# A change to a kernel

A Trainium2 kernel in raw Bass. Each change is traced through the code before it is run; then its result is given, and at the end why.

## The inputs

From the reference program:

~~~python
D_MODEL = 1024
BATCH = 1
SEQ = 512
DEPTH = 2
DEC_BATCH = 8
DEC_SEQ = 1
PAST_LEN = 4096
PAGE_SIZE = 128
N_META = 16
N_MIXERS = 2
N_RET_LAYERS = (DEPTH + 1) // 2
N_CONV_LAYERS = DEPTH // 2
RET_HEADS = 4
RET_DK = D_MODEL // RET_HEADS
RET_DV = 2 * RET_DK
RET_VDIM = RET_HEADS * RET_DV
RET_IN = 2 * D_MODEL + 2 * RET_VDIM
RET_CHUNK = 128
ROPE_BASE = 10000.0
CONV_DIM = D_MODEL
CONV_WIDTH = 3
D_FF = 2816
FFN_CONV_WIDTH = 3
NORM_EPS = 1e-6
GN_EPS = 1e-6
kernel_name = "retnet_shortconv_convffn_decoder_step"
_drawn_inputs = setup_inputs
def setup_inputs(seed: int = 0) -> dict:
    key = jax.random.key(seed)
    ks = jax.random.split(key, 20)
    nrm = jax.random.normal
    f32 = jnp.float32
    return {
        "x_prompt": nrm(ks[0], (BATCH, SEQ, D_MODEL), f32),
        "x_sample": nrm(ks[1], (DEC_BATCH, DEC_SEQ, D_MODEL), f32),
        "state_ret": 0.05 * nrm(ks[2], (N_RET_LAYERS, DEC_BATCH, RET_HEADS, RET_DK, RET_DV), f32),
        "state_conv": nrm(ks[3], (N_CONV_LAYERS, DEC_BATCH, CONV_WIDTH - 1, CONV_DIM), f32),
        "state_ffn": nrm(ks[4], (DEPTH, DEC_BATCH, FFN_CONV_WIDTH - 1, D_FF), f32),
        "meta_tokens": nrm(ks[5], (N_META, D_MODEL), f32),
        "norm_mix": 1.0 + 0.05 * nrm(ks[6], (DEPTH, D_MODEL), f32),
        "norm_ffn": 1.0 + 0.05 * nrm(ks[7], (DEPTH, D_MODEL), f32),
        "norm_final": 1.0 + 0.05 * nrm(ks[8], (D_MODEL,), f32),
        "w_ret_in": nrm(ks[9], (N_RET_LAYERS, D_MODEL, RET_IN), f32) * D_MODEL ** -0.5,
        "w_ret_out": nrm(ks[10], (N_RET_LAYERS, RET_VDIM, D_MODEL), f32) * RET_VDIM ** -0.5,
        "w_sc_in": nrm(ks[11], (N_CONV_LAYERS, D_MODEL, 3 * CONV_DIM), f32) * D_MODEL ** -0.5,
        "w_sc_conv": nrm(ks[12], (N_CONV_LAYERS, CONV_WIDTH, CONV_DIM), f32) * CONV_WIDTH ** -0.5,
        "w_sc_out": nrm(ks[13], (N_CONV_LAYERS, CONV_DIM, D_MODEL), f32) * CONV_DIM ** -0.5,
        "w_ffn_in": nrm(ks[14], (DEPTH, D_MODEL, 2 * D_FF), f32) * D_MODEL ** -0.5,
        "w_ffn_conv": nrm(ks[15], (DEPTH, FFN_CONV_WIDTH, D_FF), f32) * FFN_CONV_WIDTH ** -0.5,
        "b_ffn_conv": 0.02 * nrm(ks[16], (DEPTH, D_FF), f32),
        "w_ffn_out": nrm(ks[17], (DEPTH, D_FF, D_MODEL), f32) * D_FF ** -0.5,
    }
def setup_inputs(seed=0):
    import zlib
    import numpy as np
    out = dict(_drawn_inputs(seed))
    spreads = {}
    factors = {'b_ffn_conv': 3.849}
    for name, (base, spread) in spreads.items():
        noise = np.random.default_rng([zlib.crc32(name.encode()), seed]).standard_normal(out[name].shape)
        drawn = base * np.exp(spread * noise) if base else spread * noise
        out[name] = __import__('jax').numpy.asarray(drawn.astype(out[name].dtype))
    for name, factor in factors.items():
        out[name] = (out[name] * factor).astype(out[name].dtype)
    return out
~~~

## The kernel

This version passes the check below. Parts that the changes do not touch are left out, as marked.

~~~python
from contextlib import ExitStack
import numpy as np
import concourse.bass as bass
from concourse import mybir
F32 = mybir.dt.float32
F32R = mybir.dt.float32r
ACT = mybir.ActivationFunctionType
ALU = mybir.AluOpType
P = 128
D = 1024
KD = D // P
N_META, SEQ, NB = 16, 512, 8
TP = N_META + SEQ
T = TP + NB
HEADS, DK, DV = 4, 256, 512
VDIM = HEADS * DV
DFF = 2816
JF = DFF // P
PAST = 4096
EPS = 1e-6
BLK = [(128 * j, min(128, TP - 128 * j)) for j in range(5)]
CUT = 256
PCOL = [0, 256, 384, 656, 800]
PTOT = 824
N_LATE = TP - CUT
DEC_Q, DEC_ROW = N_LATE, 2 * N_LATE
DEC_STATE, DEC_TAIL, DEC_ALL = DEC_ROW + 5, DEC_ROW + 6, DEC_ROW + 30
TILE = 32
C_RET = 10
C_FFN = (10, 14)
N_RET = T - C_RET
N_SC = T - 12
UNIT = 1024
NR, NS = 2, 4
U_HEAD = 16
U_FFN_IN = [HEADS * U_HEAD, HEADS * U_HEAD + 44 + 22 + 24 + 8]
U_FFN_OUT = [u + 44 for u in U_FFN_IN]
U_SC_IN = U_FFN_OUT[0] + 22
U_SC_OUT = U_SC_IN + 24
U_ALL = U_FFN_OUT[1] + 22
X_SETUP = 0
PAIR_A, PAIR_B = (1, 2), (0, 3)
PAIRS = (PAIR_A, PAIR_B)
INNER = (1, 2, 3, 1)
DOWN = PAIR_A + PAIR_B
XW_RET = X_SETUP + 8 * HEADS
XW_FFN = [XW_RET + 8, XW_RET + 24]
XW_SC = XW_RET + 16
N_CONST = 9
QL_ZERO = N_CONST + 2
Z_AT = (2, 4, 7, 8)
SEED = 3
FIN_A = (0, 256)
FIN_B = (256, 520)
FIN_SQ = (0, 1, 3, 4)
FIN_STAT = (6, 1, 7)
FIN_ROWS_DVE = (1, 3, 4, 5)
FIN_ROWS_ACT = (1, 1, 2, 3)
FF_CONV, FF_BIAS, FF_ROWS = 32, 38, 40
D_MIX, D_FFN, D_FINAL, D_CONV, D_STATE, D_ROWS = 0, 2, 4, 5, 8, 24
def build(nc, io):
    ctx = ExitStack()
    def sem(name):
        return ctx.enter_context(nc.semaphore(name))
    def sb(name, shape, dt=F32, scope=ctx):
        return scope.enter_context(nc.sbuf_tensor(name, shape, dt))
    with ctx:
        X = sb("x_res", [P, KD, T])
        with ExitStack() as s0:
            YT = sb("y_t", [P, KD, 520], scope=s0)
        HH = sb("h_hi", [P, KD * T + P], F32R)
        HL = sb("h_lo", [P, KD * T + P], F32R)
        RAW = sb("w_raw", [P, NR, UNIT])
        WH = sb("w_hi", [P, NS, UNIT], F32R)
        WL = sb("w_lo", [P, NS, UNIT], F32R)
        TMP = sb("tmp", [P, 5, T])
        R = sb("rms", [P, T])
        RN = sb("rms_rows", [P, 5])
        CF = sb("ffn_consts", [P, JF, FF_ROWS])
        CD = sb("model_consts", [P, KD, D_ROWS])
        GF = [sb(f"ffn_last{l}", [P, 10, JF]) for l in range(2)]
        GC = sb("conv_last", [P, 10, KD])
        IDENT = sb("ident", [P, P])
        MEAN_D = sb("mean_d", [P, P])
        MEAN_V = sb("mean_v", [P, P])
        EPST = sb("eps", [P, 1])
        HT = sb("h_tail", [P, KD, TILE])
        SEEDT = sb("seed", [P, 8])
        MIX = sb("mix_gain", [P, KD])
        SEL = sb("row_sum", [P, NB])
        KM = TMP[:].rearrange("p a n -> p (a n)")[:, 0:2 * DV]
        KV = TMP[:].rearrange("p a n -> p (a n)")[:, 2 * T:2 * T + 2 * DV]
        VT = TMP[:, 4, 0:P]
        PS = ctx.enter_context(nc.psum_tensor("ps", [P, 8, 512], F32))
        VSCR = nc.dram_tensor("v_scratch", (NB, DV), F32, kind="Internal").ap()
        with ExitStack() as s1:
            SQ = sb("x_squares", [P, KD, T], scope=s1)
        with ExitStack() as s2:
            with ExitStack() as s3:
                VB = sb("v_bcast", [P, NB, DV], scope=s3)
            ZRH = sb("ret_z_hi", [P, 4, N_RET], F32R, scope=s2)
            ZRL = sb("ret_z_lo", [P, 4, N_RET], F32R, scope=s2)
            S = sb("states", [P, NB, 2 * DV], scope=s2)
            O = sb("q_k_or_out", [P, 4, T], scope=s2)
            Q, K = O[:, 0:2, :], O[:, 2:4, :]
            V = sb("v_rows", [P, 5, DV], scope=s2)
            KN = sb("k_rows", [P, 5, DK], scope=s2)
            G = sb("gate", [P, 4 * N_RET], scope=s2)
            PR = sb("scores", [P, PTOT], scope=s2)
            OS = sb("dec_out_rows", [P, DV], scope=s2)
            QG = sb("dec_q", [P, 2, NB], scope=s2)
            QM = sb("dec_q_spread", [P, 2, 96], scope=s2)
            KD8 = sb("dec_k", [P, 2, NB], scope=s2)
            DEC = sb("decay", [P, DEC_ALL], scope=s2)
            QL = sb("late_q_decayed", [P, 2, N_LATE + NB], scope=s2)
            COS = sb("cos_r", [P, T], scope=s2)
            SIN = sb("sin_r", [P, T], scope=s2)
        with ExitStack() as s4:
            ZH = sb("z_hi", [P, JF, N_SC], F32R, scope=s4)
            ZL = sb("z_lo", [P, JF, N_SC], F32R, scope=s4)
        with ExitStack() as s5:
            YN = sb("y_rows", [P, 4, D], scope=s5)
            YS = sb("y_samples", [P, KD, NB], scope=s5)
# ... lines 124 to 131 left out
        vb_in = [sem(f"vb_in{half}") for half in range(2)]
        head_stored, rows_seen = sem("head_stored"), sem("rows_seen")
        const_ready = sem("const_ready")
        unit_done = sem("unit_done")
        mix_in = sem("mix_in")
        part_in = [sem(f"first_part_in{n}") for n in range(2)]
        part_hi, part_lo = sem("first_part_hi"), sem("first_part_lo")
        qk_scaled = sem("qk_scaled")
        h_tail, tail_read, v_tail = sem("h_tail"), sem("v_tail_raw_read"), sem("v_tail")
        v_acc = sem("v_block_done")
        stat_done, rows_stat = sem("stat_done"), sem("rows_stat")
        score_done, knat_done, kv_done = sem("score_done"), sem("knat_done"), sem("kv_done")
        mid_done, mid_ready, ql_ready = sem("mid_kv_done"), sem("mid_kv_ready"), sem("late_q_ready")
        inner_done, samp_done, ot_done = sem("inner_done"), sem("samp_done"), sem("ot_done")
        gstat_done, gate2_done = sem("gstat_done"), sem("gate2_done")
        down_done = sem("down_done")
        hi_ready = sem("hi_ready")
        h_hi, h_sq, rstd, rows_rstd = sem("h_hi_ready"), sem("h_sq"), sem("rstd"), sem("rows_rstd")
        v_ready, kn_ready, kv_ready = sem("v_ready"), sem("kn_ready"), sem("kv_ready")
        samp_kv, o_ready, os_ready = sem("samp_kv"), sem("o_ready"), sem("os_ready")
        o_sq, g_std, g_silu, z_hi = sem("o_sq"), sem("g_std"), sem("g_silu"), sem("ret_z_hi_ready")
        conv_some, ff_silu, ff_hi = sem("conv_some"), sem("ff_silu"), sem("ff_hi")
        warm, y_ready = sem("warm"), sem("y_ready")
        lo_ready = sem("lo_ready")
        x_written, prep_step, cr_ready = sem("x_written"), sem("prep_step"), sem("cos_r_ready")
# ... lines 157 to 169 left out
        def spans(w):
            w0 = w + (-w) % 4
            at = 0 if w0 == w else 512 - w0
            return ((0, at, w0), (1, 0, 2 * w - w0))
        def halves(ap, a=2):
            if a == 2 and spans(ap.shape[-1] // 2)[0][1]:
                return ap
            return ap.rearrange("p (a n) -> p a n", a=a)
        def slot(s, w):
            at = spans(w)[0][1]
            if at:
                return PS[:].rearrange("p b n -> p (b n)")[:, 1024 * s + at:1024 * s + at + 2 * w]
            return PS[:, 2 * s:2 * s + 2, 0:w]
        def h_cols(t, k, c, n):
            return t[:, k * T + c:k * T + c + n]
# ... lines 185 to 187 left out
        def _(pool):
            pool.memset(IDENT[:], 0.0).then_inc(const_ready, 1)
            pool.memset(MEAN_D[:], 1.0 / D).then_inc(const_ready, 1)
            pool.memset(MEAN_V[:], 1.0 / DV).then_inc(const_ready, 1)
            pool.memset(EPST[:], EPS).then_inc(const_ready, 1)
            pool.memset(HH[:, KD * T:].bitcast(F32), 0.0).then_inc(const_ready, 1)
            pool.memset(HL[:, KD * T:].bitcast(F32), 0.0).then_inc(const_ready, 1)
            pool.memset(HT[:], 0.0).then_inc(const_ready, 1)
            pool.memset(TMP[:, 3, 0:NB], 0.0).then_inc(const_ready, 1)
            pool.wait_ge(const_ready, 1)
            pool.affine_select(out=IDENT[:], in_=IDENT[:], compare_op=ALU.not_equal, fill=1.0, base=0,
                               pattern=[[-1, P]], channel_multiplier=1).then_inc(const_ready, 1)
            pool.memset(SEEDT[:, 0:1], 0.0).then_inc(unit_done, NS)
            pool.memset(SEEDT[:, 1:2], 0.0).then_inc(hi_ready, NR)
            pool.memset(SEEDT[:, 2:3], 0.0).then_inc(lo_ready, NR)
            pool.memset(SEEDT[:, 3:4], 0.0).then_inc(up_read, SEED)
            pool.memset(SEEDT[:, 4:5], 0.0).then_inc(sc_read, SEED)
            pool.memset(QM[:], 0.0).then_inc(const_ready, 1)
            pool.memset(QL[:, :, N_LATE:], 0.0).then_inc(const_ready, 1)
            pool.wait_ge(ys_out, 1)
            pool.dma_start(io["y_sample"], YS[:].rearrange("p k b -> p (k b)")).then_inc(ys_sent, 16)
        @block.sync
        def _(sp):
            def load(c, m=0, i=0):
                need = m * i + (c + 1)
                sp.wait_ge(hi_ready, need)
                sp.wait_ge(lo_ready, need)
                if c == U_SC_IN + 4:
                    sp.sem_inc(head_stored, 1)
                src = w_all[bass.ds(m * i + c, 1)].rearrange("o p n -> (o p) n")
                sp.dma_start(RAW[:, c % NR, :], src).then_inc(raw_in[c % NR], 16)
            def in_heads(h, n):
                if 6 <= n <= 9:
                    sp.wait_ge(tail_read, 4 * h + (n - 5))
                load(n, U_HEAD, h)
            def x_tile(k):
                sp.dma_start(X[:, k, :], io["x_all"][:, k, :]).then_inc(x_in[k], 16)
# ... lines 225 to 241 left out
            def head(h, first):
# ... lines 243 to 246 left out
                else:
                    sp.wait_ge(s_upd, NB * h)
                sp.dma_start(DEC[:], io["decay"][h]).then_inc(dec_in, 16)
                for b in range(NB):
                    if not first:
# ... lines 252 to 255 left out
                for n in range(7, 11):
                    in_heads(h, n)
                sp.wait_ge(v_tail, 4 * h + 4)
                sp.dma_start(VSCR, V[16:24, 4, :]).then_inc(v_sent, 16)
                sp.wait_ge(v_sent, 16 * h + 16)
# ... lines 261 to 277 left out
            def ffn_units(l):
                with sp.Fori(0, JF // 2) as i:
                    for n in range(4):
                        load(U_FFN_IN[l] + n, 4, i)
                for n in range(22):
                    load(U_FFN_OUT[l] + n)
                    if n == 4:
                        sp.wait_ge(gf_kept, JF * (l + 1))
                        sp.dma_start(io["ffn_last"][l], GF[l][:].rearrange("p t j -> p (t j)")).then_inc(sent, 16)
# ... lines 287 to 303 left out
        def _(pe):
            mm = pe.matmul
            def three(s, w, lhs, xh, xl, first, last):
                wh, wl = lhs
                for n, (a, b) in enumerate(((wh, xh), (wh, xl), (wl, xh))):
                    lo = 0
                    for half, at, n_col in spans(w):
                        out = mm(PS[:, 2 * s + half, at:at + n_col], a, b[:, lo:lo + n_col],
                                 start=first and n == 0, stop=last and n == 2)
                        lo += n_col
                return out
            def unit_ready(c, m=0, i=0):
                pe.wait_ge(lo_ready, m * i + (NR + c + 1))
            def lhs_pair(c, kk, e):
                lo = kk * 256 + e * P
                return WH[:, c % NS, lo:lo + P], WL[:, c % NS, lo:lo + P]
            def pair_of_k(c0, slots, c, w, m=0, i=0, h_ready=None, between=None):
                for half in range(2):
# ... lines 322 to 331 left out
                    out.then_inc(unit_done, 1)
            def statistic(s, ones, src, w):
                lo = 0
                for half, at, n_col in spans(w):
                    out = mm(PS[:, 2 * s + half, at:at + n_col], ones[:], src[:, lo:lo + n_col], start=True, stop=True)
                    lo += n_col
                return out
            def norm_statistic(norm, x_all, n):
                pe.wait_ge(ss_sum, 7 * (norm + 1))
                pe.wait_ge(x_written, x_all)
                statistic(3, MEAN_D, TMP[:, 2, 0:n], n // 2).then_inc(stat_done, 1)
            def first_qk():
                pe.wait_ge(const_ready, 2)
                for _ in range(10):
                    mm(PS[:, 7, 0:P], MEAN_D[:], MEAN_D[:], start=True, stop=True)
                pe.wait_ge(const_ready, N_CONST)
                for k in range(KD):
                    if k < 2:
# ... lines 350 to 369 left out
            def head(h, first, last):
# ... lines 371 to 377 left out
                def v_tail_part(n):
                    for kk in range(2):
                        k = 2 * (n - 4) + kk
                        for c in range(4):
                            out = mm(PS[TILE * c:TILE * c + TILE, 0, 0:P], HT[:, k, :], RAW[:, n % NR, kk * DV + c * P:kk * DV + c * P + P],
                                     start=k == 0, stop=k == KD - 1)
                    out.then_inc(tail_read, 1)
# ... lines 385 to 410 left out
                for j, (m0, mn) in enumerate(BLK):
# ... lines 412 to 414 left out
                    if j in (3, 4):
                        out.then_inc(knat_done, 1)
                where = [(2, 0), (4, 0), (5, 0), (0, 0), (0, 144)]
                for j, (m0, mn) in enumerate(BLK):
                    if j == 0:
                        pe.wait_ge(v_ready, 3 * h + 2)
                        pe.wait_ge(v_some, 2 * h + 1)
                    elif j == 1:
                        pe.wait_ge(v_ready, 3 * h + 3)
                    elif j == 2:
                        pe.wait_ge(v_some, 2 * h + 2)
                    for e in range(2):
                        bank, at = where[j]
                        rows, m1 = (24, T) if j == 4 else (mn, CUT if j < 2 else TP)
                        out = mm(PS[0:rows, bank, at:at + m1 - m0], K[:, e, m0:m0 + rows], Q[:, e, m0:m1], start=e == 0, stop=e == 1)
                    if j in (0, 2, 4):
                        out.then_inc(score_done, 1)
                pe.wait_ge(kn_ready, 5 * h + 5)
                pe.wait_ge(v_tail, 4 * h + 4)
                for js in ((0, 1), (2, 3, 4)):
                    for e in range(2):
                        if js[0] == 2:
                            pe.wait_ge(mid_ready, 2 * h + e + 1)
                        for j in js:
                            mn = BLK[j][1]
                            out = mm(PS[:, 6 + e, :], KN[0:mn, j, e * P:(e + 1) * P], V[0:mn, j, :], start=j in (0, 2), stop=j in (1, 4))
                        if js[0] == 0:
                            out.then_inc(mid_done, 1)
                out.then_inc(kv_done, 1)
                pe.wait_ge(qm_ready, 3 * h + 3)
                for b0 in (0, 4):
                    for c in range(4):
                        pe.wait_ge(s_in[b0 + c], 16 * h + 16)
                    for e in range(2):
                        for c in range(4):
                            at = (b0 + c) * NB
                            out = mm(PS[TILE * c:TILE * c + TILE, 1, :], QM[:, e, at:at + TILE], S[:, b0 + c, e * DV:(e + 1) * DV],
                                     start=b0 == 0 and e == 0, stop=b0 == 4 and e == 1)
                out.then_inc(samp_done, 1)
                pe.wait_ge(p_ready, 5 * h + 5)
                pe.wait_ge(ql_ready, 2 * h + 2)
                pe.wait_ge(const_ready, QL_ZERO)
                for dt in range(4):
                    if dt == 2:
# ... lines 459 to 477 left out
                for dt in range(4):
                    row = mm(PS[:, 0, dt * NB:(dt + 1) * NB], OS[:, dt * P:(dt + 1) * P], SEL[:],
                             start=True, stop=True)
                row.then_inc(ot_done, 1)
                def gate_part(u, slots, kk, e):
                    k = 4 * (u % 2) + kk
                    return three(slots[e], N_RET // 2, lhs_pair(u, kk, e), h_cols(HH, k, C_RET, N_RET),
                                 h_cols(HL, k, C_RET, N_RET), k == 0, k == KD - 1)
# ... lines 486 to 539 left out
                def body(i, first):
                    if first:
                        pe.wait_ge(x_written, x_all - 2)
                        pair_of_k(c0, PAIR_A, u0, w, h_ready=8 * norm, between=lambda: norm_statistic(norm, x_all, n_in))
                        pe.wait_ge(rstd, norm + 1)
                    else:
                        pe.wait_ge(up_read, 2 * i + (JF * l + SEED))
                        pair_of_k(c0, PAIR_A, u0, w, 4, i)
                        pe.wait_ge(gate_read, 2 * i + JF * l)
                    pair_of_k(c0 + 2, PAIR_B, u0 + 2, wo, 4, i)
# ... lines 550 to 553 left out
                def down(t, c, j, kk, only=None):
                    at = kk * 512 + t * P
                    wh, wl = WH[:, c % NS, at:at + P], WL[:, c % NS, at:at + P]
                    for q, (a, z) in enumerate(((wh, ZH), (wh, ZL), (wl, ZH))):
                        lo = 0
                        for half, to, n_col in parts:
                            if only in (None, half):
                                out = mm(PS[:, 2 * DOWN[t] + half, to:to + n_col], a, z[:, j, lo:lo + n_col],
                                         start=j == 0 and q == 0, stop=j == JF - 1 and q == 2)
                            lo += n_col
                    return out
# ... lines 565 to 588 left out
            def final(down):
                def finish(half):
                    for t in range(4):
                        for v in (9, 10):
                            if half == 0 and t == 0:
                                unit_ready(U_FFN_OUT[1] + 11 + v)
                            for kk in range(2):
                                out = down(t, U_FFN_OUT[1] + 11 + v, 2 * v + kk, kk, half)
                        out.then_inc(fin_acc, 1)
                        yield t
                def row_squares(tile, half, first=False, last=False):
                    for b in (2 * half, 2 * half + 1):
                        out = mm(PS[:, FIN_STAT[half], 300 + b:301 + b], TMP[:, tile, b * P:b * P + P], MEAN_D[:, 0:1],
                                 start=first and b == 2 * half, stop=last and b == 2 * half + 1)
                    return out
                def sample_squares(tile, first=False, last=False):
                    return mm(PS[:, FIN_STAT[2], 308:316], MEAN_D[:], TMP[:, tile, SEQ:SEQ + NB], start=first, stop=last)
                def y_rows(bank, b, ks):
                    for k in ks:
                        out = pe.transpose(PS[:, bank, (k % 4) * P:(k % 4 + 1) * P], YT[:, k, b * P:b * P + P], IDENT[:])
                    out.then_inc(fin_t, 1)
# ... lines 610 to 630 left out
                pe.wait_ge(fin_sq, 8)
                row_squares(FIN_SQ[3], 1, last=True).then_inc(fin_stat, 1)
                pe.wait_ge(fin_root, 1)
                y_rows(6, 1, range(4, 8))
# ... lines 635 to 638 left out
                sample_squares(FIN_SQ[2])
                sample_squares(FIN_SQ[3], last=True).then_inc(fin_stat, 1)
                pe.wait_ge(fin_y, 8)
                y_rows(3, 2, range(4, 8))
# ... lines 643 to 683 left out
        def _(act):
# ... lines 685 to 688 left out
            def split_hi(c, m=0, i=0):
                act.wait_ge(unit_done, m * i + (c + 1))
                rounds = c // NR + 1
                act.wait_ge(raw_in[c % NR], (16 * m // NR) * i + 16 * rounds)
                fn(WH[:, c % NS, :], RAW[:, c % NR, :], ACT.Copy).then_inc(hi_ready, 1)
            def norm_tile(k, norm, c, n, g):
                if g is not None:
                    fn(h_cols(HH, k, c, n), X[:, k, c:c + n], ACT.Copy, scale=CD[:, k, g:g + 1]).then_inc(h_hi, 1)
                else:
                    fn(YT[:, k, :], X[:, k, c:c + n], ACT.Copy, scale=CD[:, k, D_FINAL:D_FINAL + 1]).then_inc(y_ready, 1)
                if k >= 2:
                    act.wait_ge(ss_sum, 7 * norm + k - 1)
                fn(TMP[:, k % 2, 0:n], X[:, k, c:c + n], ACT.Square).then_inc(h_sq, 1)
            def root(s, w, dst, done):
                fn(dst, slot(s, w), ACT.Sqrt, bias=EPST[:]).then_inc(done, 1)
            act.wait_ge(const_ready, N_CONST)
            fn(SEEDT[:, 7:8], EPST[:], ACT.Square).then_inc(warm, 1)
            def first_part(n):
                act.wait_ge(part_in[n], 16)
                fn(WH[:, 0, 256 * n:256 * n + 256], RAW[:, 0, 256 * n:256 * n + 256], ACT.Copy).then_inc(part_hi, 1)
            def round_x(k):
                act.wait_ge(x_in[k], 16)
                fn(h_cols(HH, k, 0, T), X[:, k, :], ACT.Copy, scale=MIX[:, k:k + 1]).then_inc(h_hi, 1)
            def square_x(k):
                fn(SQ[:, k, :], X[:, k, :], ACT.Square).then_inc(h_sq, 1)
# ... lines 714 to 719 left out
            act.wait_ge(raw_in[0], 16)
            fn(WH[:, 0, 512:], RAW[:, 0, 512:], ACT.Copy).then_inc(hi_ready, 1)
            round_x(2)
            round_x(3)
# ... lines 724 to 744 left out
            def head(h, first, last):
                for n in range(2 if first else 0, 5):
                    split_hi(n + NS, U_HEAD, h)
                act.wait_ge(rn_ready, 2)
                act.wait_ge(tail_read, 4 * h + 4)
                if first:
                    act.wait_ge(prep_step, 12)
                fn(VT, PS[:, 0, 0:P], ACT.Copy, scale=RN[:, 4:5]).then_inc(v_ready, 1)
                for b in (0, 2):
                    act.wait_ge(v_acc, 3 * h + b + 1)
                    fn(V[:, b, :], PS[:, 2 + b, :], ACT.Copy, scale=RN[:, b:b + 1]).then_inc(v_ready, 1)
                act.wait_ge(dec_in, 16 * h + 16)
                act.wait_ge(knat_done, 2 * h + 1)
                for j, (m0, mn) in enumerate(BLK):
                    if j == 4:
                        act.wait_ge(knat_done, 2 * h + 2)
                    src = PS[0:mn, (6, 6, 7, 7, 1)[j], (j % 2) * DK:(j % 2 + 1) * DK]
                    fn(KN[0:mn, j, :], src, ACT.Copy, scale=DEC[0:mn, DEC_ROW + j:DEC_ROW + j + 1]).then_inc(kn_ready, 1)
                for n in range(5, 7):
                    split_hi(n + NS, U_HEAD, h)
                for e in range(2):
                    act.wait_ge(mid_done, 2 * h + e + 1)
                    fn(KM[:, e * DV:(e + 1) * DV], PS[:, 6 + e, :], ACT.Copy).then_inc(mid_ready, 1)
                split_hi(7 + NS, U_HEAD, h)
                def outer(b):
                    if b in (0, NB // 2):
                        act.wait_ge(vb_in[b // (NB // 2)], 16 * h + 16)
                    if b >= 2:
                        act.wait_ge(s_upd, 8 * h + (b - 1))
                    for e in range(2):
                        at = (b % 2) * 1024 + e * DV
                        fn(G[:, at:at + DV], VB[:, b, :], ACT.Copy, scale=KD8[:, e, b:b + 1]).then_inc(samp_kv, 1)
                act.wait_ge(samp_done, h + 1)
                fn(OS[:], PS[:, 1, :], ACT.Copy).then_inc(os_ready, 1)
                outer(0)
                outer(1)
                for dt in range(4):
                    outer(dt + 2)
                    act.wait_ge(inner_done, 4 * h + (dt + 1))
                    at = 1024 * INNER[dt] + CUT
                    fn(O[:, dt, :], PS[:].rearrange("p b n -> p (b n)")[:, at:at + T], ACT.Copy).then_inc(o_ready, 1)
                outer(6)
                outer(7)
# ... lines 788 to 795 left out
                def silu(t):
                    act.wait_ge(g_lin, 4 * h + (t + 1))
                    g = G[:, t * N_RET:(t + 1) * N_RET]
                    fn(g, g, ACT.Silu).then_inc(g_silu, 1)
                def z_round(dt):
                    act.wait_ge(z_mul, 8 * h + Z_AT[dt])
                    fn(ZRH[:, dt, :], O[:, dt, C_RET:], ACT.Copy).then_inc(z_hi, 1)
                silu(0)
                silu(1)
# ... lines 805 to 823 left out
            for b in range(NB):
                act.wait_ge(s_out[b], 16 * HEADS)
            def ffn(l, norm_no):
                c0, n_in = C_FFN[l], T - C_FFN[l]
                n_out, u0 = n_in - 2, U_FFN_IN[l]
                def body(i, first):
# ... lines 830 to 834 left out
                    for t in range(2):
                        act.wait_ge(up_read, 2 * i + (JF * l + SEED + t + 1))
                        j = 2 * i + t
                        fn(TMP[:, 2 + t, 0:n_out - NB], TMP[:, t, 0:n_out - NB], ACT.Identity,
                           bias=CF[:, bass.ds(j, 1), FF_BIAS + l], scale=CF[:, bass.ds(j, 1), FF_CONV + 3 * l]).then_inc(conv_some, 1)
                        fn(TMP[:, 2 + t, n_out - NB:n_out], CF[:, bass.ds(j, 1), 16 * l:16 * l + NB].rearrange("p o b -> p (o b)"),
                           ACT.Copy).then_inc(conv_some, 1)
                    split_hi(u0 + 2 + NS, 4, i)
                    for t in range(2):
# ... lines 844 to 846 left out
                    for t in range(2):
                        act.wait_ge(ff_mul, 2 * i + (JF * l + t + 1))
                        fn(ZH[:, bass.ds(2 * i + t, 1), 0:n_out].rearrange("p o n -> p (o n)"), TMP[:, 2 + t, 0:n_out],
                           ACT.Copy).then_inc(ff_hi, 1)
                body(0, True)
                with act.Fori(1, JF // 2) as i:
                    body(i, False)
            def down_norm(l, norm_no, c, n, g):
                for m in range(22):
                    if m % 11 == 10 and (g is not None or m == 10):
                        for k in range(4 * (m // 11), 4 * (m // 11) + 4):
                            act.wait_ge(x_written, XW_FFN[l] - 8 + k + 1)
                            norm_tile(k, norm_no, c, n, g)
                    c_u = U_FFN_OUT[l] + m + NS
                    if c_u < U_ALL:
                        split_hi(c_u)
            ffn(0, 1)
            down_norm(0, 2, 12, N_SC, D_MIX + 1)
            def sc_body(i, first):
                for pair in range(2):
# ... lines 867 to 871 left out
                    for t in range(2):
                        j = 4 * i + 2 * pair + t
                        act.wait_ge(sc_read, 12 * i + (SEED + 6 * pair + 3 + t))
                        fn(TMP[:, 2 + t, 2:N_SC - NB], TMP[:, t, 0:N_SC - NB - 2], ACT.Copy,
                           scale=CD[:, bass.ds(j, 1), D_CONV]).then_inc(conv_some, 1)
                        fn(TMP[:, 2 + t, N_SC - NB:N_SC], CD[:, bass.ds(j, 1), D_STATE:D_STATE + NB].rearrange("p o b -> p (o b)"),
                           ACT.Copy).then_inc(conv_some, 1)
                    for n in range(4, 6):
                        split_hi(U_SC_IN + NS + 6 * pair + n, 12, i)
                    for t in range(2):
                        act.wait_ge(sc_read, 12 * i + (SEED + 6 * pair + 5 + t))
                        fn(ZH[:, bass.ds(4 * i + 2 * pair + t, 1), 2:].rearrange("p o n -> p (o n)"), TMP[:, 2 + t, 2:N_SC],
                           ACT.Copy).then_inc(ff_hi, 1)
            sc_body(0, True)
            with act.Fori(1, 2) as i:
# ... lines 887 to 896 left out
            def fin_square(half, t):
                c0, c1 = (FIN_A, FIN_B)[half]
                act.wait_ge(fin_x, 4 * half + t + 1)
                if half == 0 and t < 2:
                    act.wait_ge(ss_sum, 31)
                fn(TMP[:, FIN_SQ[t], c0:c1], X[:, 4 + t, 16 + c0:16 + c1], ACT.Square).then_inc(fin_sq, 1)
            def fin_scale(half, t):
                c0, c1 = (FIN_A, FIN_B)[half]
                fn(YT[:, 4 + t, c0:c1], X[:, 4 + t, 16 + c0:16 + c1], ACT.Copy, scale=CD[:, 4 + t, D_FINAL:D_FINAL + 1]).then_inc(fin_y, 1)
            def fin_rows(b, half, bank):
                fn(YN[:, b, 512 * half:512 * half + 512], PS[:, bank, :], ACT.Copy, scale=RN[:, b:b + 1]).then_inc(rows_act, 1)
# ... lines 908 to 931 left out
        def _(dve):
            tt, ts, stt = dve.tensor_tensor, dve.tensor_scalar, dve.scalar_tensor_tensor
            def split_lo(c, m=0, i=0):
                dve.wait_ge(hi_ready, m * i + (NR + c + 1))
                tt(WL[:, c % NS, :], RAW[:, c % NR, :], WH[:, c % NS, :].bitcast(F32), ALU.subtract).then_inc(lo_ready, 1)
            def norm_tile(k, norm, c, n, g):
                if g is not None:
                    dve.wait_ge(h_hi, 8 * norm + k + 1)
                    stt(h_cols(HL, k, c, n), X[:, k, c:c + n], CD[:, k, g:g + 1], h_cols(HH, k, c, n).bitcast(F32),
                        ALU.mult, ALU.subtract).then_inc(h_lo, 1)
                dve.wait_ge(h_sq, 8 * norm + k + 1)
                if k == 1:
                    tt(TMP[:, 2, 0:n], TMP[:, 0, 0:n], TMP[:, 1, 0:n], ALU.add).then_inc(ss_sum, 1)
                elif k > 1:
                    dve.wait_ge(ss_sum, 7 * norm + k - 1)
                    tt(TMP[:, 2, 0:n], TMP[:, 2, 0:n], TMP[:, k % 2, 0:n], ALU.add).then_inc(ss_sum, 1)
            dve.wait_ge(const_ready, N_CONST)
            for r in (0, 4):
                dve.tensor_copy(SEL[:, r:r + 4], IDENT[:, r:r + 3 * TILE + 4:TILE + 1]).then_inc(sel_ready, 1)
            def first_part(n):
                dve.wait_ge(part_hi, n + 1)
                at = slice(256 * n, 256 * n + 256)
                tt(WL[:, 0, at], RAW[:, 0, at], WH[:, 0, at].bitcast(F32), ALU.subtract).then_inc(part_lo, 1)
            def rest_x(k):
                dve.wait_ge(x_in[k], 16)
                dve.wait_ge(h_hi, k + 1)
                stt(h_cols(HL, k, 0, T), X[:, k, :], MIX[:, k:k + 1], h_cols(HH, k, 0, T).bitcast(F32),
                    ALU.mult, ALU.subtract).then_inc(h_lo, 1)
            def sum_x(k):
                dve.wait_ge(h_sq, k + 1)
                if k > 1:
                    dve.wait_ge(ss_sum, k - 1)
                tt(TMP[:, 2, :], SQ[:, 0, :] if k == 1 else TMP[:, 2, :], SQ[:, k, :], ALU.add).then_inc(ss_sum, 1)
# ... lines 965 to 969 left out
            dve.wait_ge(hi_ready, NR + 1)
            tt(WL[:, 0, 512:], RAW[:, 0, 512:], WH[:, 0, 512:].bitcast(F32), ALU.subtract).then_inc(lo_ready, 1)
            rest_x(2)
            rest_x(3)
# ... lines 974 to 1004 left out
            def prepare_all():
                dve.wait_ge(ffn_in, 16)
                for l in range(2):
                    st = CF[:, :, 16 * l:16 * l + 16].rearrange("p j (b r) -> p j r b", r=2)
                    w0 = FF_CONV + 3 * l
                    prepare(CF[:, :, 16 * l:16 * l + NB], st[:, :, 0, :], st[:, :, 1, :], CF[:, :, w0:w0 + 1],
                            CF[:, :, w0 + 1:w0 + 2], CF[:, :, FF_BIAS + l:FF_BIAS + l + 1], JF)
                st = CD[:, :, D_STATE:D_STATE + 16].rearrange("p j (b r) -> p j r b", r=2)
                prepare(CD[:, :, D_STATE:D_STATE + NB], st[:, :, 0, :], st[:, :, 1, :], CD[:, :, D_CONV:D_CONV + 1],
                        CD[:, :, D_CONV + 1:D_CONV + 2], None, KD)
            split_lo(NS)
            dve.wait_ge(tab_in, 32)
            def first_scale():
                dve.wait_ge(rstd, 1)
                dve.reciprocal(R[:], R[:]).then_inc(r_ready, 1)
                dve.wait_ge(rows_rstd, 2)
                dve.reciprocal(RN[:], RN[:]).then_inc(rn_ready, 2)
                dve.wait_ge(r_ready, 1)
                for t in (Q, K):
                    for e in range(2):
                        tt(t[:, e, :], t[:, e, :], R[:], ALU.mult).then_inc(qk_scaled, 1)
                tt(COS[:], COS[:], R[:], ALU.mult).then_inc(cr_ready, 1)
                tt(SIN[:], SIN[:], R[:], ALU.mult).then_inc(cr_ready, 1)
            def head(h, first, last):
                def rotate(dst, slots, scale, at):
                    p0, p1 = slot(slots[0], T // 2), slot(slots[1], T // 2)
                    t0, t1 = TMP[:, 0, :], TMP[:, 1, :]
                    for out, src, tab in ((dst[:, 0, :], p0, COS), (t0, p1, SIN), (dst[:, 1, :], p0, SIN), (t1, p1, COS)):
                        stt(halves(out), src, scale, halves(tab[:]), ALU.mult, ALU.mult).then_inc(rope, 1)
                    dve.wait_ge(rope, 12 * h + (at + 4))
                    tt(dst[:, 0, :], dst[:, 0, :], t0, ALU.subtract).then_inc(rope, 1)
                    tt(dst[:, 1, :], dst[:, 1, :], t1, ALU.add).then_inc(rope, 1)
                if not first:
# ... lines 1038 to 1053 left out
                if first:
                    prepare_all()
                    dve.wait_ge(qk_scaled, 4)
                dve.wait_ge(const_ready, N_CONST + 1)
                dve.wait_ge(dec_in, 16 * h + 16)
                dve.tensor_copy(KD8[:], K[:, :, TP:T]).then_inc(qm_ready, 1)
                ts(QG[:], Q[:, :, TP:T], DEC[:, DEC_STATE:DEC_STATE + 1], None, ALU.mult).then_inc(qm_ready, 1)
                dve.wait_ge(qm_ready, 3 * h + 2)
                dve.tensor_copy(QM[:, :, 0:NB * NB:NB + 1], QG[:]).then_inc(qm_ready, 1)
                split_lo(NS + 4, U_HEAD, h)
                dve.wait_ge(v_ready, 3 * h + 1)
                for c in range(4):
                    dve.tensor_copy(V[0:24, 4, c * P:(c + 1) * P], VT[TILE * c:TILE * c + 24, :]).then_inc(v_tail, 1)
                dve.wait_ge(rn_ready, 2)
                dve.wait_ge(v_acc, 3 * h + 2)
                ts(V[:, 1, :], PS[:, 3, :], RN[:, 1:2], None, ALU.mult).then_inc(v_some, 1)
                dve.wait_ge(unit_done, U_HEAD * h + (NS + 8))
                ts(V[:, 3, :], PS[:, 5, :], RN[:, 3:4], None, ALU.mult).then_inc(v_some, 1)
                dve.wait_ge(score_done, 3 * h + 1)
                tt(PR[:, PCOL[0]:PCOL[1]], PS[:, 2, 0:CUT], DEC[:, 0:CUT], ALU.mult).then_inc(p_ready, 1)
                dve.wait_ge(score_done, 3 * h + 2)
                tt(PR[:, PCOL[1]:PCOL[2]], PS[:, 4, 0:P], DEC[:, 0:P], ALU.mult).then_inc(p_ready, 1)
                tt(PR[:, PCOL[2]:PCOL[3]], PS[:, 5, 0:N_LATE], DEC[:, 0:N_LATE], ALU.mult).then_inc(p_ready, 1)
                dve.wait_ge(score_done, 3 * h + 3)
                tt(PR[:, PCOL[3]:PCOL[4]], PS[:, 0, 0:144], DEC[:, 0:144], ALU.mult).then_inc(p_ready, 1)
                tt(PR[0:24, PCOL[4]:PTOT], PS[0:24, 0, 144:168], DEC[0:24, DEC_TAIL:DEC_ALL], ALU.mult).then_inc(p_ready, 1)
                for e in range(2):
                    tt(QL[:, e, 0:N_LATE], Q[:, e, CUT:TP], DEC[:, DEC_Q:DEC_ROW], ALU.mult).then_inc(ql_ready, 1)
                for n in range(5, 8):
                    split_lo(NS + n, U_HEAD, h)
                def channel_sum(cols, at, dts):
                    acc = TMP[:, 4, cols.start - C_RET:cols.stop - C_RET]
                    for dt in dts:
                        if dt > 1:
                            dve.wait_ge(o_sum, 6 * h + (at + dt - 1))
                        tt(acc, O[:, 0, cols] if dt == 1 else acc, O[:, dt, cols], ALU.add).then_inc(o_sum, 1)
                def update(b):
                    if b == 0:
                        dve.wait_ge(samp_done, h + 1)
                    dve.wait_ge(s_in[b], 16 * h + 16)
                    dve.wait_ge(samp_kv, 16 * h + (2 * b + 2))
                    at = (b % 2) * 1024
                    stt(S[:, b, :], S[:, b, :], DEC[:, DEC_STATE:DEC_STATE + 1], G[:, at:at + 1024], ALU.mult, ALU.add).then_inc(s_upd, 1)
                dve.wait_ge(kv_done, h + 1)
                dve.wait_ge(mid_ready, 2 * h + 2)
# ... lines 1099 to 1105 left out
                channel_sum(prompt, 0, (3,))
                dve.wait_ge(ot_done, h + 1)
                tt(O[:, :, TP:T], O[:, :, TP:T], PS[:, 0, 0:32].rearrange("p (d b) -> p d b", b=NB), ALU.add).then_inc(ot_read, 1)
                dve.wait_ge(ot_read, h + 1)
# ... lines 1110 to 1112 left out
                for dt in range(5):
                    if dt < 4:
                        tt(halves(O[:, dt, C_RET:]), halves(O[:, dt, C_RET:]), slot(3, N_RET // 2), ALU.subtract).then_inc(o_cent, 1)
                    if dt >= 2:
                        dve.wait_ge(o_sq, 4 * h + dt)
# ... lines 1118 to 1123 left out
                def gate_linear(t):
                    tt(halves(G[:, t * N_RET:(t + 1) * N_RET]), slot((PAIR_A + PAIR_B)[t], N_RET // 2), halves(R[:, C_RET:]),
                       ALU.mult).then_inc(g_lin, 1)
                def normalise(dt):
                    tt(O[:, dt, C_RET:], O[:, dt, C_RET:], TMP[:, 4, 0:N_RET], ALU.mult).then_inc(z_mul, 1)
                def z_product(dt):
                    dve.wait_ge(g_silu, 4 * h + (dt + 1))
                    dve.wait_ge(z_mul, 8 * h + (1, 3, 5, 6)[dt])
                    tt(O[:, dt, C_RET:], O[:, dt, C_RET:], G[:, dt * N_RET:(dt + 1) * N_RET], ALU.mult).then_inc(z_mul, 1)
                def z_rest(dt):
                    dve.wait_ge(z_hi, 4 * h + (dt + 1))
                    tt(ZRL[:, dt, :], O[:, dt, C_RET:], ZRH[:, dt, :].bitcast(F32), ALU.subtract).then_inc(z_lo, 1)
                dve.wait_ge(unit_done, U_HEAD * h + (NS + 10))
                dve.wait_ge(s_upd, NB * h + NB)
# ... lines 1138 to 1316 left out
            def fin_add(half, t):
                c0, c1 = (FIN_A, FIN_B)[half]
                at = 256 if half == 0 else 0
                dve.wait_ge(fin_acc, 4 * half + t + 1)
                x = X[:, 4 + t, 16 + c0:16 + c1]
                tt(x, x, PS[:, 2 * DOWN[t] + half, at:at + c1 - c0], ALU.add).then_inc(fin_x, 1)
            def fin_sums(half, t):
                c0, c1 = (FIN_A, FIN_B)[half]
                dve.wait_ge(fin_sq, 4 * half + t + 1)
                if t == 0:
                    dve.wait_ge(ss_sum, 31)
                else:
                    dve.wait_ge(fin_sum, 3 * half + t)
                acc = TMP[:, 2, c0:c1]
                tt(acc, acc, TMP[:, FIN_SQ[t], c0:c1], ALU.add).then_inc(fin_sum, 1)
            def fin_rows(b, half, bank):
                ts(YN[:, b, 512 * half:512 * half + 512], PS[:, bank, :], RN[:, b:b + 1], None, ALU.mult).then_inc(rows_dve, 1)
# ... lines 1334 to 1386 left out
    def put(u, block):
        rows, cols = block.shape
        units[u] = block.reshape(rows // P, P, cols).transpose(1, 0, 2).reshape(P, UNIT)
# ... lines 1390 to 1415 left out
def feature_major(rows):
    n, width = rows.shape
    return rows.reshape(n, width // P, P).transpose(2, 1, 0)
_INS = ["state_ret", "state_conv", "state_ffn"]
_OUTS = [("y_prompt", (1, SEQ, D)), ("y_sample", (P, KD * NB)), ("ret_p", (1, 1, HEADS, DK, DV)),
         ("ret_s", (1, NB, HEADS, DK, DV)), ("ffn_last", (2, P, 10 * JF)), ("conv_last", (P, 10 * KD)),
         ("ffn_s0", (2, NB, DFF)), ("conv_s0", (NB, D))]
def kernel(**inputs):
# ... lines 1424 to 1437 left out
    for name, a in given.items():
        a = np.ascontiguousarray(a)
        arrays[f"in_{name}_dram"] = a
        io[name] = nc.dram_tensor(f"in_{name}_dram", a.shape, mybir.dt.from_np(a.dtype), kind="ExternalInput").ap()
    for name, shape in _OUTS:
        io[name] = nc.dram_tensor(f"out_{name}_dram", shape, F32, kind="ExternalOutput").ap()
# ... lines 1444 to 1453 left out
~~~

## The check

Each version is built for the chip and then run in the instruction-level simulator with its race detector on. The run must end, and the outputs must be finite and agree with the reference within bounds. A version can fail by a data race, a semaphore race, a deadlock, NaN or inf, wrong values, a read of memory that it has not written, or a refusal by the build. The simulator fills memory that was never written with NaN and refuses most reads of bytes that still belong to an earlier tile.

## Change 1, to the kernel above

~~~diff
--- before.py
+++ after.py
@@ -47,7 +47,8 @@
 XW_FFN = [XW_RET + 8, XW_RET + 24]
 XW_SC = XW_RET + 16
 N_CONST = 9
-QL_ZERO = N_CONST + 2
+STACK_ZERO = N_CONST + 2
+QL_ZERO = N_CONST + 3
 Z_AT = (2, 4, 7, 8)
 SEED = 3
 FIN_A = (0, 256)
@@ -104,9 +105,12 @@
             O = sb("q_k_or_out", [P, 4, T], scope=s2)
             Q, K = O[:, 0:2, :], O[:, 2:4, :]
             V = sb("v_rows", [P, 5, DV], scope=s2)
-            KN = sb("k_rows", [P, 5, DK], scope=s2)
+            KN = sb("k_rows", [P, 4, DK], scope=s2)
+            KT = sb("k_tail_stack", [P, DK], F32R, scope=s2)
             G = sb("gate", [P, 4 * N_RET], scope=s2)
             PR = sb("scores", [P, PTOT], scope=s2)
+            with ExitStack() as s6:
+                VS = sb("v_tail_stack", [P, DV], F32R, scope=s6)
             OS = sb("dec_out_rows", [P, DV], scope=s2)
             QG = sb("dec_q", [P, 2, NB], scope=s2)
             QM = sb("dec_q_spread", [P, 2, 96], scope=s2)
@@ -141,6 +145,8 @@
         v_acc = sem("v_block_done")
         stat_done, rows_stat = sem("stat_done"), sem("rows_stat")
         score_done, knat_done, kv_done = sem("score_done"), sem("knat_done"), sem("kv_done")
+        vs_zero = sem("v_tail_zero")
+        kt_hi, kt_lo, vs_hi, vs_lo = sem("k_tail_hi"), sem("k_tail_lo"), sem("v_tail_hi"), sem("v_tail_lo")
         mid_done, mid_ready, ql_ready = sem("mid_kv_done"), sem("mid_kv_ready"), sem("late_q_ready")
         inner_done, samp_done, ot_done = sem("inner_done"), sem("samp_done"), sem("ot_done")
         gstat_done, gate2_done = sem("gstat_done"), sem("gate2_done")
@@ -203,7 +209,12 @@
             pool.memset(SEEDT[:, 3:4], 0.0).then_inc(up_read, SEED)
             pool.memset(SEEDT[:, 4:5], 0.0).then_inc(sc_read, SEED)
             pool.memset(QM[:], 0.0).then_inc(const_ready, 1)
+            pool.memset(KT[:].bitcast(F32), 0.0).then_inc(const_ready, 1)
             pool.memset(QL[:, :, N_LATE:], 0.0).then_inc(const_ready, 1)
+            for h in range(HEADS):
+                if h > 0:
+                    pool.wait_ge(ot_done, h)
+                pool.memset(VS[:].bitcast(F32), 0.0).then_inc(vs_zero, 1)
             pool.wait_ge(ys_out, 1)
             pool.dma_start(io["y_sample"], YS[:].rearrange("p k b -> p (k b)")).then_inc(ys_sent, 16)
         @block.sync
@@ -429,15 +440,19 @@
                         out = mm(PS[0:rows, bank, at:at + m1 - m0], K[:, e, m0:m0 + rows], Q[:, e, m0:m1], start=e == 0, stop=e == 1)
                     if j in (0, 2, 4):
                         out.then_inc(score_done, 1)
-                pe.wait_ge(kn_ready, 5 * h + 5)
-                pe.wait_ge(v_tail, 4 * h + 4)
+                pe.wait_ge(kn_ready, 4 * h + 4)
                 for js in ((0, 1), (2, 3, 4)):
                     for e in range(2):
                         if js[0] == 2:
                             pe.wait_ge(mid_ready, 2 * h + e + 1)
-                        for j in js:
-                            mn = BLK[j][1]
-                            out = mm(PS[:, 6 + e, :], KN[0:mn, j, e * P:(e + 1) * P], V[0:mn, j, :], start=j in (0, 2), stop=j in (1, 4))
+                        for j in js[:2]:
+                            out = mm(PS[:, 6 + e, :], KN[:, j, e * P:(e + 1) * P], V[:, j, :], start=j in (0, 2), stop=j == 1)
+                        if js[0] == 2:
+                            pe.wait_ge(kt_hi, 2 * h + 2)
+                            pe.wait_ge(kt_lo, h + 1)
+                            pe.wait_ge(vs_hi, 2 * h + 2)
+                            pe.wait_ge(vs_lo, h + 1)
+                            out = mm(PS[:, 6 + e, :], KT[0:96, e * P:(e + 1) * P], VS[0:96, :], start=False, stop=True)
                         if js[0] == 0:
                             out.then_inc(mid_done, 1)
                 out.then_inc(kv_done, 1)
@@ -755,11 +770,17 @@
                     fn(V[:, b, :], PS[:, 2 + b, :], ACT.Copy, scale=RN[:, b:b + 1]).then_inc(v_ready, 1)
                 act.wait_ge(dec_in, 16 * h + 16)
                 act.wait_ge(knat_done, 2 * h + 1)
-                for j, (m0, mn) in enumerate(BLK):
-                    if j == 4:
-                        act.wait_ge(knat_done, 2 * h + 2)
-                    src = PS[0:mn, (6, 6, 7, 7, 1)[j], (j % 2) * DK:(j % 2 + 1) * DK]
-                    fn(KN[0:mn, j, :], src, ACT.Copy, scale=DEC[0:mn, DEC_ROW + j:DEC_ROW + j + 1]).then_inc(kn_ready, 1)
+                for j in range(4):
+                    src = PS[:, (6, 6, 7, 7)[j], (j % 2) * DK:(j % 2 + 1) * DK]
+                    fn(KN[:, j, :], src, ACT.Copy, scale=DEC[:, DEC_ROW + j:DEC_ROW + j + 1]).then_inc(kn_ready, 1)
+                act.wait_ge(knat_done, 2 * h + 2)
+                act.wait_ge(const_ready, STACK_ZERO)
+                for at in (0, 64):
+                    fn(KT[at:at + 16, :], PS[0:16, 1, 0:DK], ACT.Copy, scale=DEC[0:16, DEC_ROW + 4:DEC_ROW + 5]).then_inc(kt_hi, 1)
+                act.wait_ge(v_tail, 4 * h + 4)
+                act.wait_ge(vs_zero, h + 1)
+                for at in (0, 32):
+                    fn(VS[at:at + 16, :], V[0:16, 4, :], ACT.Copy).then_inc(vs_hi, 1)
                 for n in range(5, 7):
                     split_hi(n + NS, U_HEAD, h)
                 for e in range(2):
@@ -1077,6 +1098,11 @@
                 dve.wait_ge(score_done, 3 * h + 3)
                 tt(PR[:, PCOL[3]:PCOL[4]], PS[:, 0, 0:144], DEC[:, 0:144], ALU.mult).then_inc(p_ready, 1)
                 tt(PR[0:24, PCOL[4]:PTOT], PS[0:24, 0, 144:168], DEC[0:24, DEC_TAIL:DEC_ALL], ALU.mult).then_inc(p_ready, 1)
+                dve.wait_ge(kt_hi, 2 * h + 2)
+                stt(KT[32:48, :], PS[0:16, 1, 0:DK], DEC[0:16, DEC_ROW + 4:DEC_ROW + 5], KT[0:16, :].bitcast(F32),
+                    ALU.mult, ALU.subtract).then_inc(kt_lo, 1)
+                dve.wait_ge(vs_hi, 2 * h + 2)
+                tt(VS[64:80, :], V[0:16, 4, :], VS[0:16, :].bitcast(F32), ALU.subtract).then_inc(vs_lo, 1)
                 for e in range(2):
                     tt(QL[:, e, 0:N_LATE], Q[:, e, CUT:TP], DEC[:, DEC_Q:DEC_ROW], ALU.mult).then_inc(ql_ready, 1)
                 for n in range(5, 8):
~~~

### Trace

1. Hunks in order.
 - Constants: `STACK_ZERO` = 11, `QL_ZERO` = 12.
 - SBUF: `KN` shrinks from 5 to 4 blocks. `KT` is new, [128, 256] F32R. `VS` is new, [128, 512] F32R, in a nested scope `s6` that closes before `OS`.
 - Semaphores: `vs_zero`, `kt_hi`, `kt_lo`, `vs_hi`, `vs_lo`.
 - Pool: one memset of `KT` and four of `VS`, the later three behind `ot_done`.
 - PE: `kn_ready` counts by 4, the `v_tail` wait goes, and the tail product uses `KT[0:96]` and `VS[0:96]` in banks 6 and 7.
 - ACT: four `KN` copies, two `KT` copies from bank 1, two `VS` copies from `V`.
 - DVE: the remainders into `KT[32:48]` and `VS[64:80]`.

2. Constants. Before the seeds Pool increments `const_ready` by eight memsets and one `affine_select`, which is 9 = `N_CONST`. Then `QM` makes 10, `KT` 11 and `QL` 12. The DVE wait for `N_CONST + 1` still means `QM`, ACT's 11 means `KT`, and PE's 12 means `QL`. All printed increments come from Pool, in this order, so the values agree.

3. Space and aliasing. `KN` loses 256 × 4 = 1024 bytes per partition and `KT` adds 1024. `VS` takes 512 × 4 = 2048 bytes and is released when `s6` closes; `OS` then takes 2048 bytes in the same place. No growth results, but `VS` and `OS` share bytes exactly, so every crossing needs an order. `SQ` (17152 bytes) lies at the start of this region, under `ZRH`, `ZRL` and the first 320 bytes of `S`, far below `VS`, so Pool's early memset cannot strike it.

4. Does ACT overwrite `VS` with `OS` while PE still reads it? ACT does `act.wait_ge(samp_done, h + 1)` before `fn(OS[:], PS[:, 1, :]...)`. PE issues the `VS` matmuls, then the sample matmuls that carry `samp_done`. The Trainium skill's page on TensorE states that matmuls start and complete in program order, so the increment follows the last `VS` read. DVE's write and read of `VS` end at `vs_lo`, which PE waited for, so they too precede the `OS` write.

5. Does Pool's next memset strike `OS` in use? For h = 1 it waits for `ot_done` 1, carried by the last of the four `OS` transposing matmuls. Heads 2 and 3 wait for 2 and 3. ACT then waits for `vs_zero` h + 1 before writing `VS`; DVE writes after `vs_hi`, and PE reads after both. The fill therefore orders every later access. The `os_ready` wait on PE lies in left-out lines that the diff does not alter.

6. Stack contents. `BLK[4]` is (512, 16), so the tail has 16 rows. `KT` holds hi at 0:16, lo at 32:48 and hi at 64:80. `VS` holds hi at 0:16 and 32:48, and lo at 64:80. The sum is hi·hi + lo·hi + hi·lo, the three-product scheme the kernel uses in `three`. Rows 16:32, 48:64 and 80:96 must be finite and zero: `KT` is zeroed once and nothing else writes those rows; `VS`, dirtied by `OS`, is zeroed for each head. No row in 0:96 is unwritten.

7. Accumulation flags. For js (0, 1), j = 0 starts and j = 1 stops. For (2, 3, 4), `js[:2]` is (2, 3): 2 starts, neither stops, and the `KT` matmul has `start=False, stop=True`. `out` is that matmul when `kv_done` is attached, for e = 1. One group is open per bank, so no start clears another's bits.

8. Bank 1. ACT reads it after `knat_done` 2h + 2; DVE reads it after `kt_hi` 2h + 2, so those two do not meet. The next PE writer is the sample matmul, after PE waited for `kt_lo` h + 1. The score matmuls use banks 2, 4, 5 and 0. This closes.

9. `KT` across heads. ACT rewrites it at h + 1 after `knat_done` 2(h + 1) + 2, from PE matmuls issued after head h's `KT` reads. DVE's read of `KT[0:16]` finished before `kt_lo`, which PE waited for. Ordered.

10. The removed `pe.wait_ge(v_tail, 4 * h + 4)`. ACT now waits for that value before `vs_hi`, and PE waits for `vs_hi` 2h + 2 before anything later reads `V[:, 4]`. The first group reads only blocks 0 and 1, then 2 and 3, guarded by the `v_ready` and `v_some` waits in the score loop. DVE's own read of `V[0:16, 4]` after its earlier copies is covered through `vs_hi` as well. At the next head DVE rewrites `V` only after having waited for `vs_hi`, so ACT's reads are done.

11. `kn_ready`. ACT gives 4 per head: 4, 8, 12, 16; PE asks for 4h + 4. The old value 5h + 5 would never be met, and no other printed line waits on it. Parts of `head` on PE (371 to 377, 385 to 410) are left out, so nothing is claimed there.

12. Deadlock, head 0: ACT's `KT` copies need PE's natural-k matmuls; its `VS` copies need `v_tail` 4, which DVE gives before its new waits, and `vs_zero` 1, which has no wait. DVE then passes `kt_hi` 2 and `vs_hi` 2, and PE gets `kt_lo` and `vs_lo`. Can the delayed `split_lo(NS + 5)` block ACT? ACT's splits of units 9 and 10 need the RAW slots freed by units 7 and 8; `split_lo(NS + 4)` precedes the new waits. Unit 11 needs unit 9's low part, but it follows the `mid_ready` copies, and DVE's waits are already satisfied by then. Middle head: `vs_zero` 2 needs `ot_done` 1, long past. Head 3 needs `ot_done` 3. Pool's final `ys_out` wait comes after. No cycle.

13. Operand legality. The `stt` has one PSUM input; its SBUF input `KT[0:16]` and scalar `DEC[0:16]` both start in quadrant 0. The `tt` inputs `V[0:16]` and `VS[0:16]` also start there. Outputs start at 32 and 64. Each F32R remainder follows the form of `split_lo` or `norm_tile`, and the memset uses a F32 view as for `HH`. Mixing F32 and F32R matmuls in one group still adds into fp32 PSUM; the Trainium skill does not say otherwise. 512 columns fill one bank.

14. Weighing. No fault was found. The riskiest access is the `VS`/`OS` overlay, closed by `samp_done` on one side and `pool.wait_ge(ot_done, h)` with `vs_zero` on the other. What remains is an unseen `kn_ready` wait or a builder rule about mixed dtypes. The forecast is a pass.

Verdict before the run: it passes the check (chance of passing: 86 in 100).

### Result

The version passed the check. It also gave the right result on a Trainium2 chip.

## Why change 1 passed

A near version read memory that it had not written, or went out of bounds:

~~~text
RuntimeError: Attempt to read data for sbuf tensor v_tail_stack (id: 40) accessed memory that's potentially conflicting with
  - dec_out_rows (line 67, 
~~~

From that version to this one:

~~~diff
--- before.py
+++ after.py
@@ -48,6 +48,6 @@
 XW_SC = XW_RET + 16
 N_CONST = 9
-STACK_ZERO = N_CONST + 3
-QL_ZERO = N_CONST + 4
+STACK_ZERO = N_CONST + 2
+QL_ZERO = N_CONST + 3
 Z_AT = (2, 4, 7, 8)
 SEED = 3
@@ -146,4 +146,5 @@
         stat_done, rows_stat = sem("stat_done"), sem("rows_stat")
         score_done, knat_done, kv_done = sem("score_done"), sem("knat_done"), sem("kv_done")
+        vs_zero = sem("v_tail_zero")
         kt_hi, kt_lo, vs_hi, vs_lo = sem("k_tail_hi"), sem("k_tail_lo"), sem("v_tail_hi"), sem("v_tail_lo")
         mid_done, mid_ready, ql_ready = sem("mid_kv_done"), sem("mid_kv_ready"), sem("late_q_ready")
@@ -210,6 +211,9 @@
             pool.memset(QM[:], 0.0).then_inc(const_ready, 1)
             pool.memset(KT[:].bitcast(F32), 0.0).then_inc(const_ready, 1)
-            pool.memset(VS[:].bitcast(F32), 0.0).then_inc(const_ready, 1)
             pool.memset(QL[:, :, N_LATE:], 0.0).then_inc(const_ready, 1)
+            for h in range(HEADS):
+                if h > 0:
+                    pool.wait_ge(ot_done, h)
+                pool.memset(VS[:].bitcast(F32), 0.0).then_inc(vs_zero, 1)
             pool.wait_ge(ys_out, 1)
             pool.dma_start(io["y_sample"], YS[:].rearrange("p k b -> p (k b)")).then_inc(ys_sent, 16)
@@ -775,4 +779,5 @@
                     fn(KT[at:at + 16, :], PS[0:16, 1, 0:DK], ACT.Copy, scale=DEC[0:16, DEC_ROW + 4:DEC_ROW + 5]).then_inc(kt_hi, 1)
                 act.wait_ge(v_tail, 4 * h + 4)
+                act.wait_ge(vs_zero, h + 1)
                 for at in (0, 32):
                     fn(VS[at:at + 16, :], V[0:16, 4, :], ACT.Copy).then_inc(vs_hi, 1)
~~~

The weak point is the shared storage of `VS` and `OS`. `VS` is allocated in `s6`, which closes before `OS`, so both 2048-byte tensors use the same place. ACT writes `OS` in every head.

At the next head only rows 0:16, 32:48 and 64:80 of `VS` are rewritten, 48 of the 96 that PE reads in `VS[0:96, :]`. The other 48 would still be `dec_out_rows`. The per-head `pool.memset(VS[:].bitcast(F32), 0.0).then_inc(vs_zero, 1)` takes them back. `pool.wait_ge(ot_done, h)` holds it until the matmuls reading `OS` are done, and `act.wait_ge(vs_zero, h + 1)` holds the new fill behind it. In the other direction, `samp_done` follows the stack matmuls, since matmuls complete in program order by the Trainium skill's TensorE page.

The near version had one `VS` memset, counted in `const_ready`. Its message names a read of `v_tail_stack` conflicting with `dec_out_rows`: likely the PE read in head 1, the first after an `OS` write. The deciding rule is the checker's refusal of another tile's bytes, from the stated check and the message. On a chip those stale rows would meet zero rows of `KT`, so finite leftovers would add nothing; not run.

The trace in hindsight. The forecast was right. Steps 4, 5 and 6 decided it: `samp_done` guards the change from `VS` to `OS`, `ot_done` the change back, and step 6 sees that `VS`, dirtied by `OS`, must be zeroed for each head while `KT` needs it once. That is the line the near version lacked. The recounts hold: `const_ready` 9, 10, 11, 12; `SQ` 17152 bytes, 320 of them over `S`; `vs_zero` 1 to 4.

Step 5 left the `os_ready` wait, and step 11 parts of PE's `head`, to left-out lines; step 13 closed mixed F32 and F32R accumulation on the skill's silence. The pass settles these for this program, and the chip gave the right result.

To carry over. When a buffer read in full but filled only in part shares bytes with another tensor inside a loop, check that the unfilled rows are written again in every trip, after the other tensor's last read and before the new fill.
